# A change to a kernel

A Trainium2 kernel in Tile for eight cores. Each change is traced through the code before it is run; then its result is given, and at the end why.

## The inputs

From the reference program:

~~~python
D_MODEL = 1024
BATCH = 1
SEQ = 1024
DEPTH = 1
CHUNK = 64
Q_BLOCK = 128
GDN_HEADS = D_MODEL // 256
GDN_DK = 128
GDN_DV = 128
GDN_WIDTH = GDN_HEADS * GDN_DV
FOX_HEADS = D_MODEL // 128
FOX_DH = 64
FOX_WIDTH = FOX_HEADS * FOX_DH
CONV_W = 4
D_FF = 4 * D_MODEL
D_PLE = 256
LN_EPS = 1e-5
NORM_EPS = 1e-6
ALPHA = (2.0 * DEPTH) ** 0.25
BETA_INIT = (8.0 * DEPTH) ** -0.25
GDN_QK = GDN_HEADS * GDN_DK
GDN_QKV = 2 * GDN_QK + GDN_WIDTH
OFF_Z = GDN_QKV
OFF_BETA = OFF_Z + GDN_WIDTH
OFF_A = OFF_BETA + GDN_HEADS
OFF_FOX = OFF_A + GDN_HEADS
OFF_F = OFF_FOX + 3 * FOX_WIDTH
D_IN = OFF_F + FOX_HEADS
kernel_name = 'hybrid_gdn_fox_deepnorm_block'
_first_inputs = setup_float32
_narrow_inputs = setup_float32
~~~

The reference program's inputs, by name, type and shape, before any split over the cores:

~~~text
x: bfloat16 [1, 1024, 1024]
p: bfloat16 [1, 1, 1024, 256]
ln_in_g: bfloat16 [1024]
ln_in_b: bfloat16 [1024]
w_in: bfloat16 [1, 1024, 3600]
conv_w: bfloat16 [1, 4, 1536]
a_log: bfloat16 [1, 4]
dt_bias: bfloat16 [1, 4]
gdn_norm_g: bfloat16 [1, 128]
b_f: bfloat16 [1, 8]
fox_norm_g: bfloat16 [1, 64]
w_out: bfloat16 [1, 1024, 1024]
ln1_g: bfloat16 [1, 1024]
ln1_b: bfloat16 [1, 1024]
w_up: bfloat16 [1, 1024, 4096]
w_down: bfloat16 [1, 4096, 1024]
w_ple: bfloat16 [1, 256, 1024]
w_ple_gate: bfloat16 [1, 1024, 1024]
b_ple_gate: bfloat16 [1, 1024]
ln2_g: bfloat16 [1, 1024]
ln2_b: bfloat16 [1, 1024]
~~~

## The kernel

This version passes the check below.

~~~python
from contextlib import ExitStack, nullcontext
import ml_dtypes
import numpy as np
import concourse.bass as bass
from concourse import mybir
from concourse.kernels.custom_comms.mesh import tile_mesh_alltoall_device
from concourse.libnrt import ArmIdentity, PhysicalAddress
from concourse.replica_groups import get_dma_mask_from_physical
F32 = mybir.dt.float32
BF = mybir.dt.bfloat16
AF = mybir.ActivationFunctionType
OP = mybir.AluOpType
AX = mybir.AxisListType
ds = bass.ds
ALPHA = 2.0 ** 0.25
T = 8
NEG = -1e30
def input_shard_spec():
    c8 = ("core_a", "core_b", "hbm")
    return {"p": (None, None, c8, None), "x": (None, c8, None)}
ARMS = 512
def _physical_ids():
    return {(k // 128, ArmIdentity(k, n=ARMS).logical): k % 128 for k in range(ARMS)}
def _const_tables():
    i = np.arange(128)
    r, c = i[:, None], i[None, :]
    f = [(r > c), (r <= c), np.ones((128, 128))]
    b = [np.eye(128), np.where(c > r, NEG, 0.0), np.where(r > c, NEG, 0.0)]
    for s in (1, 2, 4, 8, 16, 32, 64):
        same = (r // (2 * s)) == (c // (2 * s))
        b.append((same & ((r // s) % 2 == 0) & ((c // s) % 2 == 1)) * 1.0)
    return np.concatenate(f, 1).astype(np.float32), np.concatenate(b, 1).astype(ml_dtypes.bfloat16)
def kernel(tc, ins, outs):
    nc = tc.nc
    V, S, G, PE, SY = nc.vector, nc.scalar, nc.gpsimd, nc.tensor, nc.sync
    groups = [list(range(8))]
    x, w_in = ins["x"], ins["w_in"]
    out = outs[0]
    cf_np, cb_np = _const_tables()
    cf_d = nc.inline_tensor(cf_np, name="cftab")
    cb_d = nc.inline_tensor(cb_np, name="cbtab")
    hm_d = nc.inline_tensor(np.array([[0.0], [1.0]], np.float32), name="hmtab")
    vpid = V.partition_id()
    vhalf = vpid % 2
    with ExitStack() as es:
        P = es.enter_context(tc.sbuf_pool(name="persist", bufs=1))
        WP = es.enter_context(tc.sbuf_pool(name="wts", bufs=1, side="right"))
        psA = es.enter_context(tc.psum_pool(name="psA", bufs=3))
        psF = es.enter_context(tc.psum_pool(name="psF", bufs=3))
        psT = es.enter_context(tc.psum_pool(name="psT", bufs=2))
        def pa(shape=(128, 512)):
            return psA.tile(list(shape), F32, name="pa", tag="a")
        def pf(shape=(128, 512)):
            return psF.tile(list(shape), F32, name="pf", tag="f")
        bank = []
        def pt():
            if not bank:
                t_ = psT.tile([128, 8, 128], BF, name="pt", tag="t")
                bank.extend([t_[:, 4:8, :], t_[:, 0:4, :]])
            return bank.pop()
        A = tc.alloc_tile_pool(name="phA", bufs=1, side="right")
        NW = 707
        w_sb = A.tile([128, 8, NW], BF, name="w_sb")
        def wcols(eng, pid, which):
            tab = {
                "q": (0, 128, lambda: (pid // 2) * 128), "k": (128, 128, lambda: (pid // 2) * 128 + 512),
                "v": (256, 128, lambda: (pid // 2) * 128 + 1024), "z": (512, 128, lambda: (pid // 2) * 128 + 1536),
                "fq": (384, 64, lambda: pid * 64 + 2056), "fk": (448, 64, lambda: pid * 64 + 2568),
                "fv": (640, 64, lambda: pid * 64 + 3080), "b": (704, 1, lambda: pid // 2 + 2048),
                "a": (705, 1, lambda: pid // 2 + 2052), "f": (706, 1, lambda: pid + 3592),
            }
            for nm in which:
                o, n, off = tab[nm]
                eng.dma_start(out=w_sb[:, :, o:o + n],
                              in_=w_in[0, :, ds(off(), n)].rearrange("(kc p) n -> p kc n", p=128))
        cb = P.tile([128, 10 * 128], BF, name="cb")
        pm = P.tile([46, 128], BF, name="pm")
        xo = P.tile([128, 1024], BF, name="xo")
        for n in range(2):
            SY.dma_start(out=xo[:, n * 512:(n + 1) * 512], in_=x[0, :, n * 512:(n + 1) * 512])
        S.dma_start(out=cb[:, 0:128], in_=cb_d[:, 0:128])
        for k, nm in enumerate(("ln_in_g", "ln_in_b")):
            S.dma_start(out=pm[k * 8:k * 8 + 8, :], in_=ins[nm][:].rearrange("(c p) -> c p", p=128))
        spid = SY.partition_id()
        hd_s = spid // 2
        cwv = ins["conv_w"][0]
        SY.dma_start(out=pm[36:40, :], in_=cwv[:, ds(hd_s * 128, 128)])
        SY.dma_start(out=pm[40:44, :], in_=cwv[:, ds(hd_s * 128 + 512, 128)])
        SY.dma_start(out=pm[32:36, :], in_=cwv[:, ds(hd_s * 128 + 1024, 128)])
        wcols(SY, spid, ("fv", "b", "a", "f", "k", "fq", "fk"))
        cf = P.tile([128, 3 * 128], F32, name="cf")
        SL, TU, ONE = cf[:, 0:128], cf[:, 128:256], cf[:, 256:384]
        ident, mQ, mK = (cb[:, k * 128:(k + 1) * 128] for k in range(3))
        lvl = [cb[:, (3 + k) * 128:(4 + k) * 128] for k in range(7)]
        sc = P.tile([128, 3], BF, name="sc")
        SY.dma_start(out=sc[:, 0:1], in_=ins["dt_bias"][0:1, ds(hd_s, 1)].partition_broadcast(128))
        SY.dma_start(out=sc[:, 1:2], in_=ins["b_f"][0:1, ds(spid, 1)].partition_broadcast(128))
        SY.dma_start(out=sc[:, 2:3], in_=ins["a_log"][0:1, ds(hd_s, 1)].partition_broadcast(128))
        for k, nm in enumerate(("ln1_g", "ln1_b")):
            SY.dma_start(out=pm[16 + k * 8:24 + k * 8, :], in_=ins[nm][0, :].rearrange("(c p) -> c p", p=128))
        for k in range(2):
            SY.dma_start(out=pm[44:45, k * 64:(k + 1) * 64], in_=ins["fox_norm_g"][0:1, :])
        SY.dma_start(out=pm[45:46, :], in_=ins["gdn_norm_g"][0:1, :])
        hm = P.tile([128, 1], F32, name="hm")
        SY.dma_start(out=hm[:], in_=hm_d[ds(spid % 2, 1), :].partition_broadcast(128))
        pmT = P.tile([128, 46], F32, name="pmT")
        gbT = P.tile([128, 16], F32, name="gbT")
        cvT = P.tile([128, 12], F32, name="cvT")
        mhalf = P.tile([128, 16], F32, name="mhalf")
        V.memset(mhalf[:], -0.5)
        scr = P.tile([1, 1], F32, name="scr")
        V.tensor_copy(out=scr[:], in_=mhalf[0:1, ds(vhalf, 1)])
        one1 = P.tile([128, 1], F32, name="one1")
        V.memset(one1[:], 1.0)
        onec = P.tile([128, 1], BF, name="onec")
        V.memset(onec[:], 1.0)
        onesq = P.tile([128, 128], BF, name="onesq")
        V.memset(onesq[:], 1.0)
        onerow = P.tile([1, 128], BF, name="onerow")
        V.memset(onerow[:], 1.0)
        def rpow(o, i, n, eps, scale=1.0):
            G.tensor_scalar(out=o, in0=i, scalar1=scale, scalar2=eps, op0=OP.mult, op1=OP.add)
            G.tensor_tensor(out=o, in0=o, in1=mhalf[:, 0:n], op=OP.pow)
        eps5 = P.tile([128, 3], F32, name="eps5")
        V.memset(eps5[:, 0:1], 1e-5)
        V.memset(eps5[:, 1:2], 1e-6)
        V.memset(eps5[:, 2:3], 128e-6)
        warm = P.tile([128, 1], F32, name="warm")
        G.tensor_tensor(out=warm[:], in0=one1[:], in1=mhalf[:, 0:1], op=OP.pow)
        act = {"after": None}
        def table(name):
            with after():
                act["after"] = S.preload_act_table_set(name)
        def after():
            return tc.issue_after(act["after"].ins) if act["after"] is not None else nullcontext()
        def tact(**kw):
            with after():
                act["after"] = S.activation(**kw)
        def arstd(o, i, e, scale=1.0, chain=False):
            f = tact if chain else S.activation
            f(out=o, in_=i, func=AF.Ln, scale=scale, bias=eps5[:, e:e + 1])
            f(out=o, in_=o, func=AF.Exp, scale=-0.5)
        B = tc.alloc_tile_pool(name="phB", bufs=1)
        def ln_stats(src, name, pool, chain=False):
            st = pool.tile([128, 2, 6], F32, name=name + "st")
            for k in range(2):
                V.bn_stats(out=st[:, k, :], in_=src[:, k * 512:(k + 1) * 512])
            mv = pool.tile([128, 2], F32, name=name + "mv")
            V.bn_aggr(out=mv[:], in_=st[:].rearrange("p a b -> p (a b)"))
            rs = pool.tile([128, 1], F32, name=name + "rs")
            arstd(rs[:], mv[:, 1:2], 0, chain=chain)
            return mv, rs
        hTm = A.tile([128, 8, 128], BF, name="hTm")
        hTf = A.tile([128, 8, 1024], BF, name="hTf")
        hT = hTf[:].rearrange("p r (c t) -> p r c t", c=8)
        hal = A.tile([128, 8, 3], BF, name="hal")
        pj = B.tile([128, 3, 515], BF, name="pj")
        qTa = B.tile([128, 1024], BF, name="qTa")
        kTa = B.tile([128, 1024], BF, name="kTa")
        G.memset(qTa[64:128, :], 0.0)
        G.memset(kTa[64:128, :], 0.0)
        G.memset(qTa[64:96, :], 1.0)
        G.memset(kTa[96:128, :], 1.0)
        va = B.tile([128, 8, 65], BF, name="va")
        V.memset(va[:, :, 64:65], 1.0)
        gr = B.tile([128, 8, 3], F32, name="gr")
        dg = B.tile([128, 3, 4, 128], BF, name="dg")
        cv = [B.tile([128, 512], BF, name=f"cv{i}") for i in range(3)]
        kn_, zs = (B.tile([128, 4, 128], BF, name=f"nat{i}") for i in range(2))
        so2 = B.tile([128, 4], F32, name="so2")
        sq0 = B.tile([128, 512], BF, name="sq0")
        sq1 = B.tile([128, 512], BF, name="sq1")
        scf = B.tile([128, 3], F32, name="scf")
        nega = B.tile([128, 1], F32, name="nega")
        def small(name, shape):
            return B.tile(shape, F32, name=name)
        y3, sp, lg, lf = small("y3", [128, 3, 8]), small("sp", [128, 3, 8]), small("lg", [128, 4]), small("lf", [128, 8])
        gm, eg, ekd, be = small("gm", [128, 2, 4]), small("eg", [128, 2, 4]), small("ekd", [128, 4]), small("be", [128, 4])
        spo = small("spo", [128, 2, 4])
        kev = B.tile([128, 4, 256], BF, name="kev")
        kdb, qd, khT, DT, NT, AcT, MT, QT = (
            B.tile([128, 4, 128], BF, name=nm) for nm in ("kdb", "qd", "khT", "DT", "NT", "AcT", "MT", "QT"))
        XT = [B.tile([128, 2, 128], BF, name=f"XT{g}") for g in range(2)]
        X = [B.tile([128, 2, 128], BF, name=f"X{g}") for g in range(2)]
        U = [[B.tile([128, 2, 128], BF, name=f"U{g}_{k}") for k in range(2)] for g in range(2)]
        WU = B.tile([128, 4, 256], BF, name="WU")
        Sb = B.tile([128, 2, 4, 128], BF, name="Sb")
        S32 = B.tile([128, 2, 5, 128], F32, name="S32")
        srecv = P.tile([128, 8, 128], F32, name="srecv")
        snd = B.tile([128, 8, 192], BF, name="snd")
        rcv = P.tile([128, 8, 192], BF, name="rcv")
        G.memset(snd[:, :, 64:192], 0.0)
        def split3(src, n, neg, name, w=8):
            parts = B.tile([128, w, n], BF, name=name + "p")
            cur = B.tile([128, w], F32, name=name + "c")
            V.tensor_scalar(out=cur[:], in0=src, scalar1=-1.0 if neg else 1.0, scalar2=None, op0=OP.mult)
            for k in range(n):
                V.tensor_copy(out=parts[:, :, k], in_=cur[:])
                if k < n - 1:
                    nx = B.tile([128, w], F32, name=f"{name}c{k}")
                    V.tensor_tensor(out=nx[:], in0=cur[:], in1=parts[:, :, k], op=OP.subtract)
                    cur = nx
            return parts
        def bcl(m, n=4):
            return m.unsqueeze(1).to_broadcast([128, n, 128])
        def bcs(v, h=0, n=128):
            return v[:, h * 4:h * 4 + 4].unsqueeze(2).to_broadcast([128, 4, n])
        def flat(ap):
            return ap.rearrange("p a b -> p (a b)")
        ppid = PE.partition_id()
        phalf = ppid % 2
        def front():
            p_ = pt()
            PE.transpose(out=p_[:, 0, 0:16], in_=pm[0:16, :], identity=cb[0:16, 0:16])
            V.tensor_copy(out=gbT[:], in_=p_[:, 0, 0:16])
            mv, rs = ln_stats(xo, "ln0", A)
            for n in range(2):
                sl = slice(n * 512, (n + 1) * 512)
                V.tensor_scalar(out=xo[:, sl], in0=xo[:, sl], scalar1=mv[:, 0:1], scalar2=rs[:], op0=OP.subtract, op1=OP.mult)
            with tc.collective(replica_groups=groups, shared_outs=[hTf[:]], sems=2) as cc:
                for g in range(2):
                    ps = [pt(), pt()]
                    for k in range(4):
                        c = g * 4 + k
                        PE.transpose(out=ps[k % 2][:, k // 2, :], in_=xo[:, c * 128:(c + 1) * 128], identity=ident)
                    for k in range(4):
                        c = g * 4 + k
                        o_, i_ = hTm[:, c, :], ps[k % 2][:, k // 2, :]
                        if k % 2:
                            S.activation(out=o_, in_=i_, func=AF.Identity, scale=gbT[:, c:c + 1], bias=gbT[:, 8 + c:9 + c])
                        else:
                            V.tensor_scalar(out=o_, in0=i_, scalar1=gbT[:, c:c + 1], scalar2=gbT[:, 8 + c:9 + c], op0=OP.mult, op1=OP.add)
                    cs = slice(g * 512, (g + 1) * 512)
                    cc.remote_dma_broadcast_einops(hTf[:, :, cs], flat(hTm[:, g * 4:(g + 1) * 4, :]), remote_sem=cc.sems[g], repeat="R p f -> S p R f")
                pw = pf()
                for k in range(22):
                    rhs = xo[:, ds(phalf * 512, 512)] if k == 0 else xo[:, 0:512]
                    PE.matmul(out=pw[:], lhsT=ident, rhs=rhs, start=True, stop=True)
                G.tensor_copy(out=cf[0:1, 0:1], in_=hTm[0:1, 7, 0:1])
                tick = A.tile([1, 1], BF, name="tick")
                for g in range(2):
                    cc.wait_inc(cc.sems[g], 16, acquire=[hTf[:, :, g * 512:(g + 1) * 512]])
                    if g == 0:
                        G.tensor_copy(out=tick[:], in_=hTf[0:1, 0, 0:1])
        def params():
            p_ = pt()
            PE.transpose(out=p_[:, 0, 0:12], in_=pm[32:44, :], identity=cb[32:44, 32:44])
            V.tensor_copy(out=cvT[:], in_=p_[:, 0, 0:12])
            for i in (1, 0, 2):
                for j in range(4):
                    col = (4, 8, 0)[i] + j
                    (V if i == 1 else G).tensor_scalar(out=dg[:, i, j, :], in0=ident, scalar1=cvT[:, col:col + 1], scalar2=None, op0=OP.mult)
        def params2():
            p_ = pt()
            PE.transpose(out=p_[:, 0, 0:46], in_=pm[:, :], identity=cb[0:46, 0:46])
            S.copy(out=pmT[:], in_=p_[:, 0, 0:46])
        def do_first():
            pn = [pf((128, 4, 67)) for _ in range(2)]
            pk = pf()
            for g in range(2):
                cg = range(g * 4, g * 4 + 4)
                for t in range(T):
                    for c in cg:
                        PE.matmul(out=pn[t // 4][:, t % 4, :], lhsT=hT[:, t, c, :], rhs=w_sb[:, c, 640:707], start=(c == 0 and t % 4 == 0), stop=(c == 7 and t % 4 == 3))
                for c in cg:
                    PE.matmul(out=pk[:], lhsT=w_sb[:, c, 128:256], rhs=hT[:, ds(phalf * 4, 4), c, :], start=(c == 0), stop=(c == 7))
            for h in range(2):
                V.tensor_copy(out=gr[:, h * 4:h * 4 + 4, :], in_=pn[h][:, :, 64:67])
            head()
            V.tensor_copy(out=pj[:, 1, 3:515], in_=pk[:])
            for h in range(2):
                V.tensor_copy(out=va[:, h * 4:h * 4 + 4, 0:64], in_=pn[h][:, :, 0:64])
        def do_fqk(h, eng=V):
            hs = slice(h * 512, (h + 1) * 512)
            p_ = pf()
            for c in range(8):
                PE.matmul(out=p_[:], lhsT=w_sb[:, c, 384:512], rhs=hT[:, h * 4:h * 4 + 4, c, :], start=(c == 0), stop=(c == 7))
            V.tensor_scalar(out=qTa[0:64, hs], in0=p_[0:64, :], scalar1=0.125, scalar2=None, op0=OP.mult)
            (S.copy if eng is S else V.tensor_copy)(out=kTa[0:64, hs], in_=p_[64:128, :])
        def do_halo(i):
            if i == 1:
                V.tensor_scalar(out=hal[:], in0=hT[:, 3, :, 125:128], scalar1=hm[:], scalar2=None, op0=OP.mult)
            p_ = pf((128, 3))
            for c in range(8):
                PE.matmul(out=p_[:], lhsT=w_sb[:, c, i * 128:(i + 1) * 128], rhs=hal[:, c, :], start=(c == 0), stop=(c == 7))
            V.tensor_copy(out=pj[:, i, 0:3], in_=p_[:])
        def pq(shape=(128, 512)):
            return psT.tile(list(shape), F32, name="pq", tag="t")
        def do_proj(i):
            p_ = pq()
            for n in range(2):
                for c in range(8):
                    PE.matmul(out=p_[:, n * 256:(n + 1) * 256], lhsT=w_sb[:, c, i * 128:(i + 1) * 128], rhs=hT[:, ds(phalf * 4 + n * 2, 2), c, :], start=(c == 0), stop=(c == 7))
            (V.tensor_copy if i == 2 else S.copy)(out=pj[:, i, 3:515], in_=p_[:])
        def silu2(o, i, k):
            t_ = B.tile([128, 512], F32, name="th", tag="rb" if k else "th")
            tact(out=t_[:], in_=i, func=AF.Tanh, scale=0.5)
            V.scalar_tensor_tensor(out=o, in0=t_[:], scalar=1.0, in1=i, op0=OP.add, op1=OP.mult)
        def do_conv(i):
            p_ = pf() if i == 1 else pq()
            for j in range(4):
                PE.matmul(out=p_[:], lhsT=dg[:, i, j, :], rhs=pj[:, i, j:j + 512], start=(j == 0), stop=(j == 3))
            if i == 1:
                tact(out=cv[i][:], in_=p_[:], func=AF.Silu)
            else:
                silu2(cv[i][:], p_[:], i)
        def do_z():
            p_ = pq((128, 4, 128))
            for j in range(4):
                for c in range(8):
                    PE.matmul(out=p_[:, j, :], lhsT=hT[:, ds(phalf * 4 + j, 1), c, :].rearrange("p a t -> p (a t)"), rhs=w_sb[:, c, 512:640], start=(c == 0), stop=(c == 7))
            silu2(flat(zs[:]), flat(p_[:]), 3)
        def head():
            V.tensor_copy(out=scf[:], in_=sc[:])
            V.tensor_scalar(out=y3[:, 0, :], in0=gr[:, :, 0], scalar1=-1.0, scalar2=None, op0=OP.mult)
            V.tensor_scalar(out=y3[:, 1, :], in0=gr[:, :, 1], scalar1=scf[:, 0:1], scalar2=None, op0=OP.add)
            V.tensor_scalar(out=y3[:, 2, :], in0=gr[:, :, 2], scalar1=scf[:, 1:2], scalar2=-1.0, op0=OP.add, op1=OP.mult)
            V.scalar_tensor_tensor(out=sp[:], in0=y3[:], scalar=-1.0, in1=y3[:], op0=OP.mult, op1=OP.min)
            tact(out=nega[:], in_=scf[:, 2:3], func=AF.Exp)
            tact(out=sp[:], in_=sp[:], func=AF.Exp)
            tact(out=sp[:], in_=sp[:], func=AF.Ln, bias=one1[:])
            V.scalar_tensor_tensor(out=sp[:], in0=y3[:], scalar=0.0, in1=sp[:], op0=OP.max, op1=OP.add)
            V.tensor_copy(out=spo[:], in_=sp[:, 0:2, ds(vhalf * 4, 4)])
            V.tensor_scalar(out=lg[:], in0=spo[:, 1, :], scalar1=nega[:], scalar2=-1.0, op0=OP.mult, op1=OP.mult)
            V.tensor_scalar(out=be[:], in0=spo[:, 0, :], scalar1=-1.0, scalar2=None, op0=OP.mult)
            V.tensor_scalar(out=lf[:], in0=sp[:, 2, :], scalar1=-1.0, scalar2=None, op0=OP.mult)
        def decay():
            p_ = pa((128, 2, 4))
            PE.matmul(out=p_[:, 0, :], lhsT=TU, rhs=lg[:], start=True, stop=True)
            PE.matmul(out=p_[:, 1, :], lhsT=ONE, rhs=lg[:], start=True, stop=True)
            lgT = B.tile([128, 4, 128], F32, name="lgT")
            V.tensor_tensor(out=lgT[:], in0=bcl(TU), in1=bcs(lg), op=OP.mult)
            p2 = pa((128, 4, 128))
            for j in range(4):
                PE.matmul(out=p2[:, j, :], lhsT=ident, rhs=mK, start=True, stop=False)
                PE.matmul(out=p2[:, j, :], lhsT=SL, rhs=lgT[:, j, :], start=False, stop=True)
            V.tensor_copy(out=gm[:], in_=p_[:])
            V.tensor_tensor(out=ekd[:], in0=gm[:, 1, :], in1=gm[:, 0, :], op=OP.subtract)
            V.tensor_tensor(out=ekd[:], in0=ekd[:], in1=be[:], op=OP.add)
            return p2
        def decay2(p2):
            for j in range(4):
                tact(out=DT[:, j, :], in_=p2[:, j, :], func=AF.Exp, bias=be[:, j:j + 1])
            tact(out=eg[:], in_=gm[:], func=AF.Exp)
            tact(out=ekd[:], in_=ekd[:], func=AF.Exp)
        def do_norm(i):
            if i == 2:
                p_ = pt()
                for j in range(4):
                    PE.transpose(out=p_[:, j, :], in_=cv[i][:, j * 128:(j + 1) * 128], identity=ident)
                V.tensor_copy(out=kev[:, :, 128:256], in_=p_[:, 0:4, :])
                return
            ps_ = pa()
            V.tensor_tensor(out=sq1[:], in0=cv[i][:], in1=cv[i][:], op=OP.mult)
            PE.matmul(out=ps_[:], lhsT=onesq[:], rhs=sq1[:], start=True, stop=True)
            rb = B.tile([128, 512], F32, name="rb", tag="rb")
            tact(out=rb[:], in_=ps_[:], func=AF.Ln, bias=eps5[:, 1:2])
            tact(out=rb[:], in_=rb[:], func=AF.Exp, scale=-0.5)
            decay2(decay())
            V.tensor_tensor(out=flat(khT[:]), in0=cv[i][:], in1=rb[:], op=OP.mult)
            do_norm0b(i)
        def q_norm():
            G.tensor_tensor(out=sq0[:], in0=cv[0][:], in1=cv[0][:], op=OP.mult)
            p_ = pf((128, 4))
            for j in range(4):
                PE.matmul(out=p_[:, j:j + 1], lhsT=sq0[:, j * 128:(j + 1) * 128], rhs=onec[:], start=True, stop=True)
            c_ = 4 * 128e-6
            V.tensor_scalar(out=so2[:], in0=p_[:], scalar1=4 * c_, scalar2=c_ * 16e-6, op0=OP.mult, op1=OP.add)
        def do_norm0b(i=0):
            pp = (pq, pa)[i]
            dst = (cv[0][:].rearrange("p (a b) -> p a b", b=128), khT)[i]
            p_ = pp((128, 4, 128))
            for j in range(4):
                m_ = PE.matmul(out=p_[:, j, :], lhsT=khT[:, j, :], rhs=dst[:, j, :], start=True, stop=True)
            if i:
                act["gram"] = m_
            V.tensor_tensor(out=(AcT, NT)[i][:], in0=p_[:], in1=DT[:], op=OP.mult)
            p_ = pt()
            for j in range(4):
                PE.transpose(out=p_[:, j, :], in_=dst[:, j, :], identity=ident)
            if i:
                S.copy(out=kn_[:], in_=p_[:, 0:4, :])
            else:
                V.tensor_tensor(out=qd[:], in0=p_[:, 0:4, :], in1=bcs(eg[:, 0, :]), op=OP.mult)
        def gen_inv(g):
            g2 = slice(g * 2, g * 2 + 2)
            def mask(k):
                l_ = B.tile([128, 2, 128], BF, name=f"LT{k}_{g}", tag=f"LT{k % 3}_{g}")
                act["mask"] = (V if k < 2 else G).tensor_tensor(out=l_[:], in0=NT[:, g2, :], in1=bcl(lvl[k], 2), op=OP.mult)
                return l_
            def cols(ap, s, par):
                return ap.rearrange("p (b two s) -> p b two s", two=2, s=s)[:, :, par, :]
            def half(ap, s):
                return ap.rearrange("p (b s) -> p b s", s=s)
            L = mask(0)
            act["xt"] = V.tensor_tensor(out=XT[g][:], in0=bcl(ident, 2), in1=L[:], op=OP.subtract)
            L = mask(1)
            p_ = pt()
            for j in range(2):
                act["inv"] = PE.transpose(out=p_[:, j, :], in_=XT[g][:, j, :], identity=ident)
            S.copy(out=X[g][:], in_=p_[:, 0:2, :])
            yield
            for k in range(1, 7):
                s = 1 << k
                Uk = U[g][k % 2]
                act["um"] = G.memset(cols(flat(Uk[:]), s, 1), 0.0)
                p_ = pa((128, 2, 64))
                for j in range(2):
                    PE.matmul(out=half(p_[:, j, :], s), lhsT=L[:, j, :], rhs=cols(X[g][:, j, :], s, 0), start=True, stop=True)
                S.mul(out=cols(flat(Uk[:]), s, 0), in_=half(flat(p_[:]), s), mul=-1.0)
                if k < 6:
                    L = mask(k + 1)
                yield
                pb = pa((128, 2, 2, 64))
                if k < 6:
                    for j in range(2):
                        PE.matmul(out=half(pb[:, 0, j, :], s), lhsT=ident, rhs=cols(X[g][:, j, :], s, 0), start=True, stop=False)
                        PE.matmul(out=half(pb[:, 0, j, :], s), lhsT=XT[g][:, j, :], rhs=cols(Uk[:, j, :], s, 0), start=False, stop=True)
                for j in range(2):
                    PE.matmul(out=half(pb[:, 1, j, :], s), lhsT=ident, rhs=cols(XT[g][:, j, :], s, 1), start=True, stop=False)
                    PE.matmul(out=half(pb[:, 1, j, :], s), lhsT=Uk[:, j, :], rhs=cols(XT[g][:, j, :], s, 1), start=False, stop=True)
                if k < 6:
                    S.copy(out=cols(flat(X[g][:]), s, 0), in_=half(flat(pb[:, 0, :, :]), s))
                S.copy(out=cols(flat(XT[g][:]), s, 1), in_=half(flat(pb[:, 1, :, :]), s))
                yield
        def do_WU(g):
            g2 = slice(g * 2, g * 2 + 2)
            p_ = pa((128, 2, 256))
            for j in range(2):
                act["wu"] = PE.matmul(out=p_[:, j, :], lhsT=XT[g][:, j, :], rhs=kev[:, g * 2 + j, :], start=True, stop=True)
            S.mul(out=WU[:, g2, 0:128], in_=p_[:, :, 0:128], mul=-1.0)
            V.tensor_copy(out=WU[:, g2, 128:256], in_=p_[:, :, 128:256])
            p_ = pa((128, 2, 128))
            for j in range(2):
                t = g * 2 + j
                PE.matmul(out=p_[:, j, :], lhsT=WU[:, t, 0:128], rhs=kdb[:, t, :], start=True, stop=True)
            act["mt"] = V.tensor_copy(out=MT[:, g2, :], in_=p_[:])
        def do_Q(g):
            g2 = slice(g * 2, g * 2 + 2)
            p_ = pa((128, 2, 128))
            for j in range(2):
                t = g * 2 + j
                PE.matmul(out=p_[:, j, :], lhsT=qd[:, t, :], rhs=ident, start=True, stop=False)
                PE.matmul(out=p_[:, j, :], lhsT=WU[:, t, 0:128], rhs=AcT[:, t, :], start=False, stop=True)
            V.tensor_copy(out=QT[:, g2, :], in_=p_[:])
        def step(r, t, last=False):
            p_ = pa((128, 128))
            zero = r == 0 and t == 0
            PE.matmul(out=p_[:], lhsT=kdb[:, t, :], rhs=WU[:, t, 128:256], start=True, stop=zero)
            if not zero:
                act["cmm"] = PE.matmul(out=p_[:], lhsT=MT[:, t, :], rhs=Sb[:, r, t, :], start=False, stop=True)
            for o in ([] if last else [Sb]) + [S32]:
                if zero:
                    V.tensor_copy(out=o[:, r, t + 1, :], in_=p_[:])
                else:
                    act["chain"] = V.scalar_tensor_tensor(out=o[:, r, t + 1, :], in0=S32[:, r, t, :], scalar=eg[:, 1, t:t + 1], in1=p_[:], op0=OP.mult, op1=OP.add)
        def exchange():
            with tc.collective(replica_groups=groups, shared_outs=[srecv[:]], sems=1) as cc:
                (sem,) = cc.sems
                cc.remote_dma_broadcast_einops(srecv[:], S32[:, 0, 4, :], remote_sem=sem, repeat="R p f -> S p R f")
                cc.wait_inc(sem, 16, acquire=[srecv[:]])
            src = srecv[:, ds((vpid // 2) * 2, 1), :].rearrange("p a f -> p (a f)")
            V.tensor_scalar(out=Sb[:, 1, 0, :], in0=src, scalar1=hm[:], scalar2=None, op0=OP.mult)
            act["init"] = V.tensor_scalar(out=S32[:, 1, 0, :], in0=src, scalar1=hm[:], scalar2=None, op0=OP.mult)
        def do_O():
            p_ = pa((128, 4, 128))
            so = B.tile([128, 4], F32, name="so")
            for j in range(4):
                PE.matmul(out=p_[:, j, :], lhsT=AcT[:, j, :], rhs=WU[:, j, 128:256], start=True, stop=False)
                PE.matmul(out=p_[:, j, :], lhsT=QT[:, j, :], rhs=Sb[:, 1, j, :], start=False, stop=True)
            oj = B.tile([128, 128], BF, name="oj")
            oz = B.tile([128, 4, 128], BF, name="oz")
            V.tensor_tensor(out=oz[:], in0=p_[:], in1=zs[:], op=OP.mult)
            for j in range(4):
                S.activation(out=oj[:], in_=p_[:, j, :], func=AF.Square, scale=2.0 / 128 ** 0.5, accum_out=so[:, j:j + 1])
            V.tensor_tensor(out=so[:], in0=so[:], in1=so2[:], op=OP.add)
            tact(out=so[:], in_=so[:], func=AF.Ln)
            tact(out=so[:], in_=so[:], func=AF.Exp, scale=-0.5)
            V.tensor_tensor(out=snd[:, ds(vhalf * 4, 4), 64:192], in0=oz[:], in1=so[:].unsqueeze(2).to_broadcast([128, 4, 128]), op=OP.mult)
        def foxc():
            ones8 = B.tile([128, 8], F32, name="ones8")
            V.memset(ones8[:], 1.0)
            lfe = B.tile([128, 8], F32, name="lfe")
            V.tensor_tensor_scan(out=lfe[:], data0=ones8[:], data1=lf[:], initial=0.0, op0=OP.mult, op1=OP.add)
            V.tensor_tensor(out=lfe[:], in0=lfe[:], in1=lf[:], op=OP.subtract)
            p_ = pf((128, 8))
            PE.matmul(out=p_[:], lhsT=TU, rhs=lf[:], start=True, stop=False)
            PE.matmul(out=p_[:], lhsT=ONE, rhs=lfe[:], start=False, stop=True)
            return split3(p_[:], 3, True, "cp")
        def foxc2(cp):
            for h in range(2):
                p_ = pf()
                for j in range(4):
                    PE.matmul(out=p_[64:67, j * 128:(j + 1) * 128], lhsT=cp[:, h * 4 + j, :], rhs=ident, start=True, stop=True)
                V.tensor_copy(out=kTa[64:67, h * 512:(h + 1) * 512], in_=p_[64:67, :])
        mx = B.tile([128, 4, 2], F32, name="mx")
        M = B.tile([128, 8], F32, name="M")
        mp = B.tile([128, 8], BF, name="mp")
        den = B.tile([128, 8], F32, name="den")
        f1 = B.tile([128, 8], F32, name="f1")
        f2 = B.tile([128, 8], F32, name="f2")
        def gen_F1(lo, hi):
            for qt in range(lo, hi):
                for k0 in range(0, (qt + 1) * 128, 512):
                    n = min(512, (qt + 1) * 128 - k0)
                    p_ = pf()
                    last = k0 + n == (qt + 1) * 128
                    PE.matmul(out=p_[:, 0:n], lhsT=qTa[0:67, qt * 128:(qt + 1) * 128], rhs=kTa[0:67, k0:k0 + n], start=True, stop=not last)
                    if last:
                        PE.matmul(out=p_[:, n - 128:n], lhsT=ident, rhs=mQ, start=False, stop=True)
                    o_ = M[:, qt:qt + 1] if qt < 4 else mx[:, qt - 4, k0 // 512:k0 // 512 + 1]
                    V.tensor_reduce(out=o_, in_=p_[:, 0:n], axis=AX.X, op=OP.max)
                    yield
        def do_F1n(hq):
            q4 = slice(hq * 4, hq * 4 + 4)
            if hq:
                V.tensor_tensor(out=M[:, 4:8], in0=mx[:, :, 0], in1=mx[:, :, 1], op=OP.max)
            V.tensor_scalar(out=mp[:, q4], in0=M[:, q4], scalar1=-1.0, scalar2=None, op0=OP.mult)
            p_ = pf()
            for j in range(4):
                t = hq * 4 + j
                PE.matmul(out=p_[96:97, j * 128:(j + 1) * 128], lhsT=mp[:, t:t + 1], rhs=ident, start=True, stop=True)
            tact(out=qTa[96:97, hq * 512:(hq + 1) * 512], in_=p_[96:97, :], func=AF.Copy)
        PT = [[], []]
        def gen_F2(hq):
            for kt in range(hq * 4 + 4):
                q0 = max(kt * 128, hq * 512)
                n = (hq + 1) * 512 - q0
                t_ = B.tile([128, n], BF, name=f"PT{kt}_{hq}")
                p_ = pf()
                first = q0 == kt * 128
                PE.matmul(out=p_[:, 0:n], lhsT=kTa[0:97, kt * 128:(kt + 1) * 128], rhs=qTa[0:97, q0:q0 + n], start=True, stop=not first)
                if first:
                    PE.matmul(out=p_[:, 0:128], lhsT=ident, rhs=mK, start=False, stop=True)
                tact(out=t_[:], in_=p_[:, 0:n], func=AF.Exp)
                PT[hq].append((t_, 512 - n))
                yield
        def do_PV(hq):
            q4 = slice(hq * 4, hq * 4 + 4)
            p_ = pf((128, 4, 65))
            for j in range(4):
                qt = hq * 4 + j
                for kt in range(qt + 1):
                    act["pv"] = PE.matmul(out=p_[:, j, :], lhsT=PT[hq][kt][0][:, j * 128 - PT[hq][kt][1]:(j + 1) * 128 - PT[hq][kt][1]], rhs=va[:, kt, :], start=(kt == 0), stop=(kt == qt))
            act["o", hq] = p_
        def do_Fn(hq):
            q4 = slice(hq * 4, hq * 4 + 4)
            p_ = act["o", hq]
            f_ = f1[:, q4]
            if hq:
                fj = B.tile([128, 64], BF, name="fj")
                for j in range(4):
                    S.activation(out=fj[:], in_=p_[:, j, 0:64], func=AF.Square, accum_out=f1[:, 4 + j:5 + j])
            else:
                fs = B.tile([128, 4, 64], F32, name="fs")
                V.tensor_copy(out=fs[:], in_=p_[:, :, 0:64])
                V.tensor_tensor(out=fs[:], in0=fs[:], in1=fs[:], op=OP.mult)
                V.tensor_reduce(out=f_, in_=fs[:], axis=AX.X, op=OP.add)
            V.tensor_copy(out=den[:, q4], in_=p_[:, :, 64])
            V.scalar_tensor_tensor(out=f2[:, q4], in0=den[:, q4], scalar=64e-6, in1=den[:, q4], op0=OP.mult, op1=OP.mult)
            V.tensor_tensor(out=f_, in0=f_, in1=f2[:, q4], op=OP.add)
            tact(out=f_, in_=f_, func=AF.Ln, scale=1.0 / 64)
            tact(out=f_, in_=f_, func=AF.Exp, scale=-0.5)
            V.tensor_tensor(out=snd[:, q4, 0:64], in0=p_[:, :, 0:64], in1=f_.unsqueeze(2).to_broadcast([128, 4, 64]), op=OP.mult)
        hA = P.tile([128, 1024], BF, name="hA")
        ple = P.tile([128, 1024], BF, name="ple")
        def side():
            with tc.issue_after(act["kdb"].ins), tc.issue_after(act["um"].ins):
                G.tensor_tensor(out=hA[:], in0=xo[:], in1=bc["g0"][:], op=OP.mult)
            G.tensor_tensor(out=hA[:], in0=hA[:], in1=bc["b0"][:], op=OP.add)
            G.tensor_scalar(out=hA[:], in0=hA[:], scalar1=ALPHA, scalar2=None, op0=OP.mult)
            p_ = pt()
            for k in range(2):
                PE.transpose(out=p_[:, k, :], in_=p_sb[:, k * 128:(k + 1) * 128], identity=ident)
            pT = P.tile([128, 2, 128], BF, name="pT")
            S.copy(out=pT[:], in_=p_[:, 0:2, :])
            for n in range(2):
                p_ = pf()
                for k in range(2):
                    act["ple"] = PE.matmul(out=p_[:], lhsT=pT[:, k, :], rhs=w_p[:, k, n * 512:(n + 1) * 512], start=(k == 0), stop=(k == 1))
                S.copy(out=ple[:, n * 512:(n + 1) * 512], in_=p_[:])
        def keep_warm(n, ins):
            pw = psF.tile([128, 512], F32, name="pw", tag="f")
            with tc.issue_after(ins.ins):
                for _ in range(n):
                    PE.matmul(out=pw[:], lhsT=ident, rhs=cb[:, 0:512], start=True, stop=True)
        def run(*gens):
            live = list(gens)
            while live:
                for g in list(live):
                    try:
                        next(g)
                    except StopIteration:
                        live.remove(g)
        table("natural_log_exp_and_others")
        params()
        front()
        SY.dma_start(out=cf[:], in_=cf_d[:, :])
        SY.dma_start(out=cb[:, 128:1280], in_=cb_d[:, 128:1280])
        wcols(SY, spid, ("v", "q", "z"))
        w_o = WP.tile([128, 8, 1024], BF, name="w_o", tag="w_o")
        SY.dma_start(out=w_o[:], in_=ins["w_out"][0].rearrange("(c p) n -> p c n", p=128))
        w_p = WP.tile([128, 2, 1024], BF, name="w_p")
        SY.dma_start(out=w_p[:], in_=ins["w_ple"][0].rearrange("(c p) n -> p c n", p=128))
        p_sb = P.tile([128, 256], BF, name="p_sb")
        SY.dma_start(out=p_sb[:], in_=ins["p"][0, 0])
        bg = P.tile([1, 1024], BF, name="bg")
        SY.dma_start(out=bg[:], in_=ins["b_ple_gate"][0:1, :])
        bc = {}
        def load_bc(nm, ap, tag):
            bc[nm] = P.tile([128, 1024], BF, name="bc_" + nm, tag=tag)
            SY.dma_start(out=bc[nm][:], in_=ap.partition_broadcast(128))
        load_bc("g0", ins["ln_in_g"][:].unsqueeze(0), "bcg")
        load_bc("b0", ins["ln_in_b"][:].unsqueeze(0), "bcb")
        wup = ins["w_up"][0].rearrange("(c p) n -> p c n", p=128)
        wdn = ins["w_down"][0].rearrange("(c p) n -> p c n", p=128)
        w_u = []
        def late(t_, src):
            V.tensor_copy(out=t_[0:1, 0, 0:1], in_=src[0:1, 0, 0:1])
        def load_up(pool, j, src=None, **kw):
            t_ = pool.tile([128, 8, 512], BF, name=f"wu{j}", **kw)
            if src is not None:
                late(t_, src)
            SY.dma_start(out=t_[:], in_=wup[:, :, j * 512:(j + 1) * 512])
            w_u.append(t_)
        for j in range(3):
            load_up(WP, j, tag=f"R{j}")
        do_first()
        do_halo(1)
        table("silu_and_others")
        do_conv(1)
        table("natural_log_exp_and_others")
        do_norm(1)
        do_fqk(0)
        cp = foxc()
        do_fqk(1, S)
        with tc.issue_after(act["gram"].ins):
            do_proj(2)
            for i in (2, 0):
                do_halo(i)
        run(gen_inv(0), gen_inv(1))
        with tc.issue_after(act["mask"].ins):
            G.tensor_tensor(out=kev[:, :, 0:128], in0=kn_[:], in1=bcs(eg[:, 0, :]), op=OP.mult)
            act["kdb"] = G.tensor_tensor(out=kdb[:], in0=kn_[:], in1=bcs(ekd), op=OP.mult)
        table("exp_and_others")
        with tc.issue_after(act["inv"].ins):
            with tc.issue_after(act["xt"].ins):
                foxc2(cp)
            run(gen_F1(0, 2))
            do_conv(2)
            do_norm(2)
            run(gen_F1(2, 5))
            do_proj(0)
            do_F1n(0)
            run(gen_F1(5, 7))
            do_conv(0)
        for g in range(2):
            do_WU(g)
        for t in range(4):
            step(0, t, t == 3)
        with tc.issue_after(act["wu"].ins):
            run(gen_F2(0))
            with tc.issue_after(act["mt"].ins):
                run(gen_F1(7, 8))
            do_F1n(1)
            do_z()
            table("natural_log_exp_and_others")
            do_norm0b()
            q_norm()
        exchange()
        sc2 = gen_F2(1)
        for _ in range(3):
            next(sc2)
        for t in range(3):
            step(1, t)
            with tc.issue_after(act["cmm"].ins):
                for _ in range((2, 2, 1)[t]):
                    next(sc2)
        for g in range(2):
            do_Q(g)
        A.release()
        D = es.enter_context(tc.sbuf_pool(name="wd", bufs=1, side="right", reuse_waits="tile"))
        for j in range(3, 6):
            t_ = D.tile([128, 8, 512], BF, name=f"wu{j}", tag=f"D{j}")
            if j > 3:
                late(t_, srecv)
            SY.dma_start(out=t_[:], in_=wup[:, :, j * 512:(j + 1) * 512])
            w_u.append(t_)
        do_O()
        with tc.issue_after(act["chain"].ins):
            for hq in range(2):
                do_PV(hq)
            for hq in range(2):
                do_Fn(hq)
        with tc.issue_after(act["cmm"].ins), after():
            params2()
            keep_warm(12, act["pv"])
            side()
            keep_warm(8, act["ple"])
        load_bc("g1", ins["ln1_g"][0:1, :], "bcg")
        load_bc("b1", ins["ln1_b"][0:1, :], "bcb")
        load_bc("g2", ins["ln2_g"][0:1, :], "bcg2")
        load_bc("b2", ins["ln2_b"][0:1, :], "bcb2")
        tile_mesh_alltoall_device(tc, rcv[:], snd[:], replica_groups=groups)
        B.release()
        C = es.enter_context(tc.sbuf_pool(name="phC", bufs=1, reuse_waits="tile"))
        for j in range(6, 8):
            t_ = D.tile([128, 8, 512], BF, name=f"wu{j}", tag=f"D{j}")
            late(t_, rcv)
            SY.dma_start(out=t_[:], in_=wup[:, :, j * 512:(j + 1) * 512])
            w_u.append(t_)
        w_g = WP.tile([128, 8, 1024], BF, name="w_g")
        late(w_g, rcv)
        SY.dma_start(out=w_g[:], in_=ins["w_ple_gate"][0].rearrange("(c p) n -> p c n", p=128))
        w_d = []
        for j in range(3):
            t_ = (D if j < 1 else C).tile([128, 4, 1024], BF, name=f"wd{j}")
            late(t_, rcv)
            SY.dma_start(out=t_[:], in_=wdn[:, j * 4:(j + 1) * 4, :])
            w_d.append(t_)
        rf = C.tile([128, 8, 64], BF, name="rf")
        V.tensor_copy(out=rf[:], in_=rcv[:, :, 0:64])
        ro = C.tile([128, 4, 128], BF, name="ro")
        rg = rcv[:].rearrange("p (h a) n -> p h a n", a=2)
        V.tensor_tensor(out=ro[:], in0=rg[:, :, 0, 64:192], in1=rg[:, :, 1, 64:192], op=OP.add)
        oT = C.tile([128, 8, 128], BF, name="oT")
        p1, p_ = pt(), pt()
        for c in range(4):
            PE.transpose(out=p1[:, c, :], in_=rf[:, 2 * c:2 * c + 2, :].rearrange("p a f -> p (a f)"), identity=ident)
        for c in range(4):
            PE.transpose(out=p_[:, c, :], in_=ro[:, c, :], identity=ident)
        S.activation(out=oT[:, 4:8, :], in_=p1, func=AF.Identity, scale=pmT[:, 44:45])
        V.tensor_scalar(out=oT[:, 0:4, :], in0=p_, scalar1=pmT[:, 45:46], scalar2=None, op0=OP.mult)
        CUT = ((0, 512), (512, 256), (768, 256))
        QTR = [slice(k * 256, (k + 1) * 256) for k in range(4)]
        def ln_pieces(psums, add, nm):
            r = C.tile([128, 768], F32, name=nm, tag="r1")
            st = C.tile([128, 4, 6], F32, name=nm + "st")
            for p_, (o, w) in zip(psums[:2], CUT):
                add(r[:, o:o + w], p_[:, 0:w], slice(o, o + w))
            rq = [r[:, QTR[k]] for k in range(3)] + [psums[2][:, 0:256]]
            for k in range(4):
                V.bn_stats(out=st[:, k, :], in_=rq[k])
            mv = C.tile([128, 2], F32, name=nm + "mv")
            V.bn_aggr(out=mv[:], in_=st[:].rearrange("p a b -> p (a b)"))
            rs = C.tile([128, 2], F32, name=nm + "rs")
            arstd(rs[:, 0:1], mv[:, 1:2], 0, chain=True)
            return rq, mv, rs
        def shift(mv, rs):
            V.scalar_tensor_tensor(out=rs[:, 1:2], in0=mv[:, 0:1], scalar=-1.0, in1=rs[:, 0:1], op0=OP.mult, op1=OP.mult)
        def normed(out, rq, mv, rs, k):
            if k % 2 == 0:
                V.tensor_scalar(out=out[:, QTR[k]], in0=rq[k], scalar1=mv[:, 0:1], scalar2=rs[:, 0:1], op0=OP.subtract, op1=OP.mult)
            else:
                tact(out=out[:, QTR[k]], in_=rq[k], func=AF.Identity, scale=rs[:, 0:1], bias=rs[:, 1:2])
        mix = []
        for o, w in CUT:
            p_ = pf()
            mix.append(p_)
            if o == 768:
                PE.matmul(out=p_[:, 0:w], lhsT=ident, rhs=hA[:, o:o + w], start=True, stop=False)
            for c in (4, 5, 6, 7, 0, 1, 2, 3):
                m_ = PE.matmul(out=p_[:, 0:w], lhsT=oT[:, c, :], rhs=w_o[:, c, o:o + w], start=(c == 4 and o < 768), stop=(c == 3))
        keep_warm(12, m_)
        r1, mv, rs = ln_pieces(mix, lambda o_, p_, sl: V.tensor_tensor(out=o_, in0=hA[:, sl], in1=p_, op=OP.add), "r1")
        shift(mv, rs)
        n1 = C.tile([128, 1024], BF, name="n1")
        for k in range(4):
            normed(n1, r1, mv, rs, k)
        ph = [pt(), pt()]
        h1T = C.tile([128, 8, 128], BF, name="h1T")
        for c in range(8):
            PE.transpose(out=ph[c % 2][:, c // 2, :], in_=n1[:, c * 128:(c + 1) * 128], identity=ident)
        for c in range(8):
            if c % 2 == 0:
                tact(out=h1T[:, c, :], in_=ph[0][:, c // 2, :], func=AF.Identity, scale=pmT[:, 16 + c:17 + c], bias=pmT[:, 24 + c:25 + c])
            else:
                V.tensor_scalar(out=h1T[:, c, :], in0=ph[1][:, c // 2, :], scalar1=pmT[:, 16 + c:17 + c], scalar2=pmT[:, 24 + c:25 + c], op0=OP.mult, op1=OP.add)
        base = C.tile([128, 1024], F32, name="base")
        G.tensor_tensor(out=base[:], in0=n1[:], in1=bc["g1"][:], op=OP.mult)
        G.tensor_tensor(out=base[:], in0=base[:], in1=bc["b1"][:], op=OP.add)
        ff = [pf() for _ in CUT]
        aT = C.tile([128, 32, 128], BF, name="aT")
        for g in range(8):
            p_ = pa((128, 4, 128))
            for j in range(4):
                f = g * 4 + j
                for c in range(8):
                    PE.matmul(out=p_[:, j, :], lhsT=w_u[g][:, c, j * 128:(j + 1) * 128], rhs=h1T[:, c, :], start=(c == 0), stop=(c == 7))
            rl = C.tile([128, 4, 128], BF, name=f"rl{g % 3}", tag=f"rl{g % 3}")
            S.activation(out=rl[:], in_=p_[:], func=AF.Relu)
            V.tensor_tensor(out=aT[:, g * 4:(g + 1) * 4, :], in0=rl[:], in1=rl[:], op=OP.mult)
        for j in range(3, 8):
            pool_, tag_ = (WP, f"R{j - 3}") if j < 6 else (D, f"D{j - 3}")
            t_ = pool_.tile([128, 4, 1024], BF, name=f"wd{j}", tag=tag_)
            SY.dma_start(out=t_[:], in_=wdn[:, j * 4:(j + 1) * 4, :])
            w_d.append(t_)
        sig = C.tile([128, 1024], F32, name="sig")
        table("sigmoid_and_others")
        for n in range(2):
            sl = slice(n * 512, (n + 1) * 512)
            p_ = pa()
            PE.matmul(out=p_[:], lhsT=onerow[:], rhs=bg[:, sl], start=True, stop=False)
            for c in range(8):
                PE.matmul(out=p_[:], lhsT=h1T[:, c, :], rhs=w_g[:, c, sl], start=False, stop=(c == 7))
            tact(out=sig[:, sl], in_=p_[:], func=AF.Sigmoid)
        table("natural_log_exp_and_others")
        G.tensor_tensor(out=sig[:], in0=sig[:], in1=ple[:], op=OP.mult)
        G.tensor_scalar(out=base[:], in0=base[:], scalar1=ALPHA, scalar2=None, op0=OP.mult)
        G.tensor_tensor(out=base[:], in0=base[:], in1=sig[:], op=OP.add)
        baseb = C.tile([128, 256], BF, name="baseb")
        G.tensor_copy(out=baseb[:], in_=base[:, 768:1024])
        for p_, (o, w) in zip(ff, CUT):
            for f in range(32):
                if f == 16 and o == 768:
                    PE.matmul(out=p_[:, 0:w], lhsT=ident, rhs=baseb[:], start=False, stop=False)
                PE.matmul(out=p_[:, 0:w], lhsT=aT[:, f, :], rhs=w_d[f // 4][:, f % 4, o:o + w], start=(f == 0), stop=(f == 31))
        y, mv, rs = ln_pieces(ff, lambda o_, p_, sl: V.tensor_tensor(out=o_, in0=p_, in1=base[:, sl], op=OP.add), "y")
        nf = C.tile([128, 1024], BF, name="nf")
        fin = C.tile([128, 1024], BF, name="fin")
        gth = WP.tile([128, 8, 1024], BF, name="gth", tag="w_o")
        nmu = C.tile([128, 1], F32, name="nmu")
        f_ = V.tensor_scalar(out=nmu[:], in0=mv[:, 0:1], scalar1=-1.0, scalar2=None, op0=OP.mult)
        tact(out=rs[:, 1:2], in_=nmu[:], func=AF.Identity, scale=rs[:, 0:1])
        for k in (2, 3):
            tact(out=nf[:, QTR[k]], in_=y[k], func=AF.Identity, scale=rs[:, 0:1], bias=rs[:, 1:2])
        for k, sl in enumerate(QTR):
            with tc.issue_after(f_.ins):
                if k < 2:
                    f_ = V.scalar_tensor_tensor(out=nf[:, sl], in0=y[k], scalar=mv[:, 0:1], in1=bc["g2"][:, sl], op0=OP.subtract, op1=OP.mult)
                else:
                    f_ = V.tensor_tensor(out=nf[:, sl], in0=nf[:, sl], in1=bc["g2"][:, sl], op=OP.mult)
            with tc.issue_after(f_.ins):
                if k < 2:
                    f_ = V.scalar_tensor_tensor(out=fin[:, sl], in0=nf[:, sl], scalar=rs[:, 0:1], in1=bc["b2"][:, sl], op0=OP.mult, op1=OP.add)
                else:
                    f_ = V.tensor_tensor(out=fin[:, sl], in0=nf[:, sl], in1=bc["b2"][:, sl], op=OP.add)
        phys = _physical_ids()
        with tc.collective(replica_groups=groups, shared_outs=[gth[:]], sems=4) as cc:
            for arm in tc.SwitchCoreId([mybir.EngineType.Pool, mybir.EngineType.SP], n=ARMS):
                rank = arm.logical % 8
                chip = [phys[(arm.node_id_4, arm.logical - rank + r)] for r in range(8)]
                masks = [get_dma_mask_from_physical(chip[r], chip[0]) for r in range(8)]
                if rank:
                    pa0 = PhysicalAddress.from_phys(chip[0], node_id=arm.node_id_4)
                    for k, sl in enumerate(QTR):
                        cc.remote_dma(gth[:, rank, sl], fin[:, sl], remote_sem=cc.sems[k], pid=pa0.pnc, routing_id=pa0.rid, dma_engine_mask=masks[rank])
                else:
                    cc.wait_entry_barrier(synchronizes=[gth[:]])
                    for k in range(2):
                        h_ = slice(k * 512, (k + 1) * 512)
                        SY.dma_start(out=out[0, 0:128, h_], in_=fin[:, h_])
                    for k, sl in enumerate(QTR):
                        cc.wait_inc(cc.sems[k], sum(bin(m).count("1") for m in masks[1:]), acquire=[gth[:, 1:8, sl]])
                        SY.dma_start(out=out[0, 128:1024, sl].rearrange("(r p) f -> p r f", p=128), in_=gth[:, 1:8, sl])
~~~

## The check

Each version is built for the chip and then run in the instruction-level simulator with its race detector on. The run must end, and the outputs must be finite and agree with the reference within bounds. A version can fail by a data race, a semaphore race, a deadlock, NaN or inf, wrong values, a read of memory that it has not written, or a refusal by the build. The simulator fills memory that was never written with NaN and refuses most reads of bytes that still belong to an earlier tile. Tile gives a tile its slot at its first write; tiles of one tag take their slots in the order in which the code first writes them, while other ready work may be reordered; a deadlock over slots is found when the kernel is built.

## Change 1, to the kernel above

~~~diff
--- before.py
+++ after.py
@@ -704,6 +704,17 @@
         tile_mesh_alltoall_device(tc, rcv[:], snd[:], replica_groups=groups)
         B.release()
         C = es.enter_context(tc.sbuf_pool(name="phC", bufs=1, reuse_waits="tile"))
+        oT = C.tile([128, 8, 128], BF, name="oT")
+        p1, p_ = pt(), pa((128, 4, 128))
+        for c in range(4):
+            PE.transpose(out=p1[:, c, :], in_=rcv[:, 2 * c:2 * c + 2, 0:64], identity=ident)
+        for c in range(4):
+            for h in range(2):
+                PE.matmul(out=p_[:, c, :], lhsT=rcv[:, 2 * c + h, 64:192], rhs=ident, start=(h == 0), stop=(h == 1))
+        V.tensor_scalar(out=oT[:, 4:6, :], in0=p1[:, 0:2, :], scalar1=pmT[:, 44:45], scalar2=None, op0=OP.mult)
+        S.activation(out=oT[:, 6:8, :], in_=p1[:, 2:4, :], func=AF.Identity, scale=pmT[:, 44:45])
+        V.tensor_scalar(out=oT[:, 0:2, :], in0=p_[:, 0:2, :], scalar1=pmT[:, 45:46], scalar2=None, op0=OP.mult)
+        S.activation(out=oT[:, 2:4, :], in_=p_[:, 2:4, :], func=AF.Identity, scale=pmT[:, 45:46])
         for j in range(6, 8):
             t_ = D.tile([128, 8, 512], BF, name=f"wu{j}", tag=f"D{j}")
             late(t_, rcv)
@@ -718,19 +729,6 @@
             late(t_, rcv)
             SY.dma_start(out=t_[:], in_=wdn[:, j * 4:(j + 1) * 4, :])
             w_d.append(t_)
-        rf = C.tile([128, 8, 64], BF, name="rf")
-        V.tensor_copy(out=rf[:], in_=rcv[:, :, 0:64])
-        ro = C.tile([128, 4, 128], BF, name="ro")
-        rg = rcv[:].rearrange("p (h a) n -> p h a n", a=2)
-        V.tensor_tensor(out=ro[:], in0=rg[:, :, 0, 64:192], in1=rg[:, :, 1, 64:192], op=OP.add)
-        oT = C.tile([128, 8, 128], BF, name="oT")
-        p1, p_ = pt(), pt()
-        for c in range(4):
-            PE.transpose(out=p1[:, c, :], in_=rf[:, 2 * c:2 * c + 2, :].rearrange("p a f -> p (a f)"), identity=ident)
-        for c in range(4):
-            PE.transpose(out=p_[:, c, :], in_=ro[:, c, :], identity=ident)
-        S.activation(out=oT[:, 4:8, :], in_=p1, func=AF.Identity, scale=pmT[:, 44:45])
-        V.tensor_scalar(out=oT[:, 0:4, :], in0=p_, scalar1=pmT[:, 45:46], scalar2=None, op0=OP.mult)
         CUT = ((0, 512), (512, 256), (768, 256))
         QTR = [slice(k * 256, (k + 1) * 256) for k in range(4)]
         def ln_pieces(psums, add, nm):
@@ -761,7 +759,7 @@
                 PE.matmul(out=p_[:, 0:w], lhsT=ident, rhs=hA[:, o:o + w], start=True, stop=False)
             for c in (4, 5, 6, 7, 0, 1, 2, 3):
                 m_ = PE.matmul(out=p_[:, 0:w], lhsT=oT[:, c, :], rhs=w_o[:, c, o:o + w], start=(c == 4 and o < 768), stop=(c == 3))
-        keep_warm(12, m_)
+        keep_warm(8, m_)
         r1, mv, rs = ln_pieces(mix, lambda o_, p_, sl: V.tensor_tensor(out=o_, in0=hA[:, sl], in1=p_, op=OP.add), "r1")
         shift(mv, rs)
         n1 = C.tile([128, 1024], BF, name="n1")
~~~

### Trace

1. The hunks, in order.
 - Hunk 1 adds, right after pool `C` opens: `oT`, `p1` from `pt()` (tag "t"), `p_` from `pa()` (tag "a"), four transposes of `rcv[:, 2c:2c+2, 0:64]`, eight matmuls on `rcv[:, 2c+h, 64:192]` against `ident`, and four evacuations split between Vector and Scalar.
 - Hunk 2 removes `rf`, `ro`, `rg`, the old `oT` allocation, two sets of transposes and two evacuations.
 - Hunk 3 cuts `keep_warm(12, m_)` to 8.

2. Who writes `rcv` before the first read? The only writer is `tile_mesh_alltoall_device(tc, rcv[:], snd[:], ...)`, traced before `B.release()`. Formerly the first readers were Vector instructions in `late` and the `rf` copy; now TensorE reads it directly. `rcv` is one tile of `P`, so the read-after-write edge is recorded for whichever engine reads. TensorE reading a collective's result also occurs in `do_first` with `hT`. All 8 blocks of 192 columns are received, so columns 0:64 and 64:192 are all written. The new reads at c=3 are blocks 6:8 and block 7, in bounds.

3. Values of the gated-delta half. For c=0: h=0 gives `rcv[:, 0, 64:192].T @ ident` with `start=True`, and h=1 adds `rcv[:, 1, 64:192].T`. The result is [dv, token], the transpose of the former `ro[:, 0, :]`. For c=3 the blocks are 6 and 7, which match `rg[:, 3, 0]` and `rg[:, 3, 1]`. The old sum was rounded to bf16 before its transpose; the new one stays fp32. One of the two addends is zero, since `snd[:, :, 64:192]` is cleared and each core fills only `ds(vhalf * 4, 4)`. The value is thus the same.

4. Do the four groups in one bank clear each other? `p_` is 4 x 128 x 4 = 2048 bytes, one bank. The Trainium skill's page on PSUM says a `first_mm` clears the bits of the whole bank on the quadrants it writes, not the data. Issue is c=0 (h=0, h=1), c=1 (h=0, h=1), and so on: when c=1 starts, c=0 has already taken its second addend. No group is open across another's start, and matmuls complete in program order. At c=3 the first three slices keep their data. It holds.

5. Values of the attention half. The old input was `rf[:, 2c:2c+2, :]` flattened, so column a*64+f became output row a*64+f. The new input, walked in the order (2, 64), has strides 192 and 1 and gives the same 128 elements. For c=2 it covers blocks 4 and 5. `oT[:, 4:6]` takes `p1[:, 0:2]` and `oT[:, 6:8]` takes `p1[:, 2:4]`, both with column 44 of `pmT`; `oT[:, 0:2]` and `oT[:, 2:4]` take `p_` with column 45. All eight slices are written once with the former scale.

6. Is a [128, 2, 64] operand legal as the input of a transpose? The partition dimension is still dim 0, with 128 rows. The free size is 128, which matches the 128 output partitions. The later steps stay inside one partition's row of 8 x 192 elements, so no partition is crossed. The Trainium skill's page on SBUF describes an operand as a start address with step/count pairs, a 4-D layout, which has room for this shape. It cannot be flattened, because the step between blocks is 192, and the removed code had a compact copy before its flatten. Elsewhere multi-dimensional free patterns appear only on the moving side, as in `rhs=hT[:, ds(phalf * 4, 4), c, :]`; every other stationary operand has one free dimension. If `in_` is loaded as the stationary operand, fast weight load takes 128 non-fp32 columns in four chunks of 32, here starting at elements 0, 32, 192, 224. The TensorE page calls chunks packed or strided and bounds the column step; it does not say what happens with two free dimensions. The printed lines show no check that refuses it. This stays the open risk of the version.

7. Now the bank halves. `pt()` opens a tile on odd calls, handing out `0:4`, then `4:8`. Calls before this point: `params` 1, `front` 1 + 4, `do_norm0b(1)` 1, two `gen_inv` 2, `do_norm(2)` 1, `do_norm0b()` 1, `params2` 1, `side` 1: thirteen. So `p1` is call 14, the upper half of `side`'s tile, as before. Formerly `p_` was 15 and `ph` 16 and 17, in two tiles; now `ph` is 15 and 16, both halves of one bank.

8. Does that shift create a bank collision? `ph[0]` is read by `tact` on Scalar and `ph[1]` by Vector, and TensorE writes both. Both are slices of the same tile, and same-bank accesses of two engines within one tile are serialised by Tile. Cost is time only. Transposes clear bits and overwrite, and nothing accumulates in that bank. The 128-element bf16 outputs are even and start on multiples of 256 bytes, so each pair fills an aligned word.

9. Do `p1` and `p_` collide through their split readers? Vector reads `p1[:, 0:2]` while Scalar reads `p1[:, 2:4]`, the same bank. The skill's PSUM page calls read against read a collision too. Here again the two are accesses to one tile by two engines, so the tracker adds the edge. The same edge separates `p_[:, 0:2]` on Vector from `p_[:, 2:4]` on Scalar.

10. Slots. Tag "t" has 2 buffers; `p1` needs no new one, since its tile was opened by `side`. The new `p_` is an additional tag "a" tile with 3 buffers. The preceding one is `do_O`'s, whose readers precede the `snd` write, hence the all-to-all. The next are `pa` tiles in the `w_u` loop. No old tile waits on a later one.

11. Could the move block Vector or Scalar? The four evacuations now come before the `late` writes in code order. They wait on TensorE, which waits on `rcv`, the psum slot and `ident`; none waits on a `late` write or a weight DMA. `pmT` comes from `params2`, earlier. No cycle forms.

12. Space in `C`: `oT` is 2048 bytes as before, and `rf` and `ro` (1024 bytes each) disappear. `oT` may land on a different former tile of `B`; `reuse_waits="tile"` puts waits on the previous occupants before its first write. Of the removed names `rf`, `ro` and `rg`, none is used later.

13. Operand rules: Vector and Scalar read PSUM, one tensor input each, with scalars from `pmT` [128, 1]. Writes go to SBUF. Both matmul operands are bf16, accumulating in fp32.

14. `keep_warm(8, m_)` writes only `pw`, which nobody reads; eight matmuls instead of twelve change no data and no slot count.

15. Weighing: values, accumulation, banks, slots and ordering close. The riskiest new access is the strided two-dimension transpose input of step 6; its 128 elements in the right order and its 128 output rows close its values, while acceptance by the build rests on the operand form having room for it. The forecast is a pass, with a build refusal as the main alternative.

Verdict before the run: it passes the check (chance of passing: 70 in 100).

### Result

The version was refused by the build.

~~~text
AssertionError: matmul: the stationary operand (lhsT) lowers to [[1536, 128], [192, 2], [1, 64]], which must be a [K, M] pattern with exactly one free dimension (got 3 dims including the partition dim); slice or rearrange lhsT so its free dims merge (the compiler back end: "RHS AP can only have one free dimension")
~~~

## Trying a fix

Step 6 named this open risk: the transpose's `in_` is the stationary operand, here two blocks of 64 elements 192 apart in rows of 1536, and the build wants one free dimension. The repair must give each instruction one block; `h` picks block and 64-partition half, without a compact copy.

~~~diff
--- before.py
+++ after.py
@@ -708,5 +708,6 @@
         p1, p_ = pt(), pa((128, 4, 128))
         for c in range(4):
-            PE.transpose(out=p1[:, c, :], in_=rcv[:, 2 * c:2 * c + 2, 0:64], identity=ident)
+            for h in range(2):
+                PE.transpose(out=p1[h * 64:(h + 1) * 64, c, :], in_=rcv[:, 2 * c + h, 0:64], identity=ident)
         for c in range(4):
             for h in range(2):
~~~

Each `in_` becomes 128 partitions by 64 adjacent elements, and its output fills partitions 0:64 or 64:128 of `p1[:, c, :]`, the old row order. The matmul operands `rcv[:, 2 * c + h, 64:192]` already have one free dimension. The new risk is a transpose whose output starts at partition 64; `foxc2` already starts a matmul output there. Slots, bank halves and space are unchanged, so a pass is likely. Chance of passing: 85 in 100.

The patched version passed the check.

The run confirms that the build accepts both half-width transposes and that the outputs agree; it was not run on a chip. The patch cures the fault: no stationary operand keeps two free dimensions, and no order is added. It gives up one transpose per `c` for two, eight in all. The direct reads of `rcv` and the cut to `keep_warm(8, m_)` stay, but no run tested either alone. The other new stationary operand, `rcv[:, 2 * c + h, 64:192]`, needs no mending.

## Why change 1 failed

The deciding rule comes from the build's message: the stationary operand must be a `[K, M]` pattern with exactly one free dimension. Two free dimensions of more than one element each merge only if the outer step equals the inner step times the inner count, and the slice of `rcv` has an outer step of 192 over 64 elements of step 1. The removed lines were protected by `rf`, a packed `[128, 8, 64]` tile, where two neighbouring blocks of 64 merge into 128 under `"p a f -> p (a f)"`.

On a chip. The build refuses this version, so no program exists and nothing reaches a chip.

The trace in hindsight. Step 6 found the right place and the right doubt, but leaned on the wrong rule and left it as the open risk. It took room for the shape from the SBUF page's general 4-D operand, without settling whether the stationary operand takes that form. It also reported "The printed lines show no check that refuses it", which is only the absence of a rule. Step 15 then let acceptance rest on that layout having room, and its forecast of a pass was wrong.

The printed code pointed the other way. Step 6 itself saw that every other stationary operand has one free dimension, while moving operands have several, and that the removed code made a compact copy before its flatten. Step 13 checked dtypes and memories but not the operand's dimensions.

Step 7's count of thirteen earlier calls holds, and the patched version leaves it unchanged, since `p1` still comes from one call of `pt()`.

To carry over. When a change drops a packing copy and feeds a strided slice straight to a transpose or as `lhsT`, work out its steps and counts after merging: outside the DoubleRow perf modes the stationary operand may keep only one free dimension, although a moving operand may have more.
